# A change to a kernel

A Trainium2 kernel in Tile. Each change is traced through the code before it is run; then its result is given, and at the end why.

## The inputs

From the reference program:

~~~python
D_MODEL = 1024
BATCH = 1
SEQ = 512
DEPTH = 2
N_META = 16
CHUNK = 64
EPS = 1e-6
HG_HEADS = 4
HG_DIM = 128
HG_WIDTH = HG_HEADS * HG_DIM
RET_HEADS = 4
RET_DK = 32
RET_DV = 64
RET_QK_WIDTH = RET_HEADS * RET_DK
RET_V_WIDTH = RET_HEADS * RET_DV
ROPE_BASE = 10000.0
LRU_WIDTH = 256
LRU_BLOCKS = 4
LRU_BLOCK = LRU_WIDTH // LRU_BLOCKS
LRU_CONV = 4
LRU_C = 8.0
D_MIX = HG_WIDTH + RET_V_WIDTH + LRU_WIDTH
IN_SIZES = (HG_WIDTH, HG_WIDTH, HG_WIDTH, HG_WIDTH,
            RET_QK_WIDTH, RET_QK_WIDTH, RET_V_WIDTH, RET_V_WIDTH,
            LRU_WIDTH, LRU_WIDTH)
IN_COLS = sum(IN_SIZES)
IN_SPLITS = tuple(int(s) for s in np.cumsum(IN_SIZES)[:-1])
D_FF = 2816
FFN_CONV = 3
kernel_name = "hymba_hgrn2_retention_rglru_convffn"
_drawn_inputs = setup_inputs
def setup_inputs(seed: int = 0) -> dict:
    key = jax.random.key(seed)
    ks = jax.random.split(key, 24)
    f32 = jnp.float32
    def nrm(k, shape, scale):
        return scale * jax.random.normal(k, shape, f32)
    a_c = jax.random.uniform(ks[10], (DEPTH, LRU_WIDTH), f32, 0.9, 0.999)
    s = a_c ** (1.0 / LRU_C)
    return {
        "x": nrm(ks[0], (BATCH, SEQ, D_MODEL), 1.0),
        "meta_tokens": nrm(ks[1], (N_META, D_MODEL), 1.0),
        "norm_mix_g": 1.0 + nrm(ks[2], (DEPTH, D_MODEL), 0.02),
        "w_in": nrm(ks[3], (DEPTH, D_MODEL, IN_COLS), D_MODEL ** -0.5),
        "hg_lb_logits": nrm(ks[4], (DEPTH, HG_WIDTH), 0.1),
        "hg_norm_g": 1.0 + nrm(ks[5], (DEPTH, HG_DIM), 0.02),
        "ret_norm_g": 1.0 + nrm(ks[6], (DEPTH, RET_DV), 0.02),
        "lru_conv_w": nrm(ks[7], (DEPTH, LRU_CONV, LRU_WIDTH), LRU_CONV ** -0.5),
        "lru_conv_b": nrm(ks[8], (DEPTH, LRU_WIDTH), 0.01),
        "lru_gate_a_w": nrm(ks[9], (DEPTH, LRU_BLOCKS, LRU_BLOCK, LRU_BLOCK), LRU_BLOCK ** -0.5),
        "lru_gate_a_b": nrm(ks[11], (DEPTH, LRU_WIDTH), 0.01),
        "lru_gate_i_w": nrm(ks[12], (DEPTH, LRU_BLOCKS, LRU_BLOCK, LRU_BLOCK), LRU_BLOCK ** -0.5),
        "lru_gate_i_b": nrm(ks[13], (DEPTH, LRU_WIDTH), 0.01),
        "lru_lambda": jnp.log(s) - jnp.log1p(-s),
        "w_out": nrm(ks[14], (DEPTH, D_MIX, D_MODEL), D_MIX ** -0.5),
        "norm_ffn_g": 1.0 + nrm(ks[15], (DEPTH, D_MODEL), 0.02),
        "ffn_w_up": nrm(ks[16], (DEPTH, D_MODEL, 2 * D_FF), D_MODEL ** -0.5),
        "ffn_conv_w": nrm(ks[17], (DEPTH, FFN_CONV, 2 * D_FF), FFN_CONV ** -0.5),
        "ffn_conv_b": nrm(ks[18], (DEPTH, 2 * D_FF), 0.01),
        "ffn_w_down": nrm(ks[19], (DEPTH, D_FF, D_MODEL), D_FF ** -0.5),
        "final_norm_g": 1.0 + nrm(ks[20], (D_MODEL,), 0.02),
    }
def setup_inputs(seed=0):
    import zlib
    import numpy as np
    out = dict(_drawn_inputs(seed))
    spreads = {}
    factors = {'hg_lb_logits': 8.0,
     'hg_norm_g': 4.603,
     'ret_norm_g': 6.436,
     'lru_gate_a_b': 64.0,
     'lru_gate_i_b': 64.0,
     'norm_ffn_g': 2.734,
     'ffn_conv_b': 5.629,
     'final_norm_g': 8.699,
     'lru_conv_b': 5.655}
    for name, (base, spread) in spreads.items():
        noise = np.random.default_rng([zlib.crc32(name.encode()), seed]).standard_normal(out[name].shape)
        drawn = base * np.exp(spread * noise) if base else spread * noise
        out[name] = __import__('jax').numpy.asarray(drawn.astype(out[name].dtype))
    for name, factor in factors.items():
        out[name] = (out[name] * factor).astype(out[name].dtype)
    return out
~~~

## The kernel

This version passes the check below. Parts that the changes do not touch are left out, as marked.

~~~python
import math
from contextlib import ExitStack, nullcontext
import numpy as np
import concourse.bass as bass
import concourse.tile as tile
from concourse import mybir
from concourse._compat import with_exitstack
F32 = mybir.dt.float32
F32R = mybir.dt.float32r
I32 = mybir.dt.int32
AF = mybir.ActivationFunctionType
ALU = mybir.AluOpType
AX = mybir.AxisListType
PSUM = bass.MemoryType.PSUM
P = 128
D = 1024
KD = D // P
SEQ = 512
META = 16
T = SEQ + META
TP = 560
CH = 112
NCH = 5
DEPTH = 2
HH = 4
EPS = 1e-6
NIN = 26
NFF = 22
GROUPS = ((0, 7), (7, 14), (14, 22))
LRU_WAIT = 7.0
NORM_WAIT = 5.0
MAXH = 2
TB = 10
HP = {'h': 400, 'r': 400, 'n': 400, 'f': 400, 's': 400, 'w': 800}
RET_WAIT = 0.5
LEVEL_WAIT = 2.8
W_BT = 1.6
W_ST = 2.2
W_PV = 1.8
W_QX = 1.0
W_VC = 0.9
W_KT = 1.0
W_NH = 2.5
W_RN = 2.5
W_DIA = 0.8
W_VT = 0.5
H_WAIT = 1.5
B_WAIT = 4.0
FIRST = ('x04', 'x48', 'i', 'p', 'w', 'y08', 'w', 'w', 'k')
W_NB = 2.0
NWARM = 13
NWARM2 = 4
NWARM3 = 4
PRE0 = 0
CON_WAIT = 14.0
FIRST0 = 4
RW = CH + CH // 2
K_M1, K_M2, K_M4A, K_M4B, K_M8, K_M16A, K_M16B, NMK = 0, 56, 112, 168, 224, 280, 328, 376
HALVES = ((0, 264), (264, 264))
M_HQ, M_HF, M_HI, M_HG, M_RQ, M_RK, M_RV, M_RG, M_LX, M_LY = 0, 4, 8, 12, 16, 17, 18, 20, 22, 24
C_GMIX, C_GFFN, C_GFIN = 0, 8, 16
C_HGG, C_RETG = 24, 25
C_CW, C_CB, C_BA, C_BI = 26, 34, 36, 38
C_FW = 40
C_FB = C_FW + 3 * 2 * NFF
NPAR = C_FB + 2 * NFF
C_LAM, C_LB = 0, 2 * DEPTH
NPRE = C_LB + 4 * DEPTH
K_ID, K_CEN, K_DIAG, K_CAUS, K_KVM, K_HEAD, K_G112 = 0, 128, 256, 368, 480, 736, 740
NKON = 742
@with_exitstack
def hybrid_trunk_kernel(ctx, tc, x, w_in, w_out, w_up, w_down, par, pre_in, lru_w, kon, msk, rope, out):
    nc = tc.nc
    V, S, G, PE = nc.vector, nc.scalar, nc.gpsimd, nc.tensor
    const = ctx.enter_context(tc.tile_pool(name="const", bufs=1))
    wpool = ctx.enter_context(tc.tile_pool(name="wpool", bufs=4))
    apool = ctx.enter_context(tc.tile_pool(name="apool", bufs=8))
    tpool = ctx.enter_context(tc.tile_pool(name="tpool", bufs=1))
    ps_mm = ctx.enter_context(tc.tile_pool(name="ps_mm", bufs=4, space=PSUM))
    ps_mx = ctx.enter_context(tc.tile_pool(name="ps_mx", bufs=4, space=PSUM))
    uid = [0]
    def nm(s):
        uid[0] += 1
        return f"{s}_{uid[0]}"
    def big(tag="t", bufs=TB, shape=(P, TP), dt=F32):
        return tpool.tile(list(shape), dt, tag=tag, name=nm(tag), bufs=bufs)
    def half(tag="hs", bufs=4):
        return tpool.tile([P, 264], F32, tag=tag, name=nm(tag), bufs=bufs)
    clk = [0.0]
    live = []
    queued = []
    done = set()
    def mm(o, a, b, start=True, stop=True):
        PE.matmul(o, a, b, start=start, stop=stop)
        n = 1
        for d in b.shape[1:]:
            n *= d
        clk[0] += (n / 2400 + 0.003) if b.dtype == F32R else (4 * max(n, 64) / 2400 + 0.006)
    def tr(o, a, n=P):
        PE.transpose(o, a, ident[0:n, 0:n])
        clk[0] += 0.22
    def launch(key, gen, wait):
        queued.append([gen, clk[0] + wait, key])
    def tick():
        heads = sum(1 for m in live if m[2][0] == "h")
        for m in list(queued):
            if m[2][0] == "h":
                if heads >= MAXH:
                    continue
                heads += 1
            queued.remove(m)
            live.append(m)
        for m in list(live):
            if clk[0] >= m[1]:
                try:
                    with tc.high_priority(HP[m[2][0]]) if HP.get(m[2][0]) else nullcontext():
                        d = next(m[0])
                    m[1] = d + clk[0]
                except StopIteration:
                    live.remove(m)
                    done.add(m[2])
    def finish(key):
        while key not in done:
            clk[0] += 0.3
            tick()
    def mx():
        return ps_mx.tile([P, 512], F32, tag="mx", name=nm("mx"))
    hT = const.tile([P, KD, T], F32, tag="hT", name="hT")
    xh = const.tile([P, KD, T], F32R, tag="xh", name="xh")
    xl = const.tile([P, KD, T], F32R, tag="xl", name="xl")
    kc = const.tile([P, NKON], F32, tag="kc", name="kc")
    mk = const.tile([P, NMK], I32, tag="mk", name="mk")
    pr = [const.tile([P, NPAR], F32, tag=f"pr{l}", name=f"pr{l}") for l in range(DEPTH)]
    gw = [const.tile([P, 4, P], F32, tag=f"gw{l}", name=f"gw{l}") for l in range(DEPTH)]
    pre = const.tile([P, NPRE], F32, tag="pre", name="pre")
    mean0 = const.tile([P, 1], F32, tag="mean0", name="mean0")
    ones = const.tile([P, P], F32, tag="ones", name="ones")
    eps = const.tile([P, 1], F32, tag="eps", name="eps")
    one = const.tile([P, 1], F32, tag="one", name="one")
    neg = const.tile([P, 1], F32, tag="neg", name="neg")
    lbt = const.tile([P, 3, HH], F32, tag="lbt", name="lbt")
    lru_c = [const.tile([P, 2], F32, tag=f"lc{l}", name=f"lc{l}") for l in range(DEPTH)]
# ... lines 143 to 150 left out
    def hgrn_in(h):
        return [M_HF + h, M_HQ + h, M_HI + h]
    order_in = ([M_LX] + hgrn_in(0) + [M_LX + 1] + hgrn_in(1) + [M_RK, M_RQ, M_RV, M_RV + 1]
                + hgrn_in(2) + [M_LY, M_LY + 1] + hgrn_in(3) + [M_HG, M_RG, M_RG + 1, M_HG + 1, M_HG + 2, M_HG + 3])
    for l in range(DEPTH):
        for m in order_in:
            units.append((w_in[l, m], KD))
        for m in range(KD):
            units.append((w_out[l, m], KD))
        for g, (k0, k1) in enumerate(GROUPS):
            ups = [(w_up[l, c], KD) for j in range(k0, k1) for c in (j, NFF + j)]
            dns = [(w_down[l, m, :, a:b, :], b - a) for (a, b) in (GROUPS[g],) for m in range(KD)]
            if g > 0:
                prev = units[-KD:]
                del units[-KD:]
                units += ups[:2] + prev + ups[2:] + dns
            else:
                units += ups + dns
    raws, ready = {}, {}
    n_raw, n_prep, n_pop = [0], [0], [0]
    def fetch(upto):
        while n_raw[0] <= min(upto, len(units) - 1):
            i = n_raw[0]
            src, kn = units[i]
            r = wpool.tile([P, KD * P], F32, tag="raw", name=nm("raw"), bufs=3)
            nc.sync.dma_start(r[:, 0:kn * P].rearrange("p (k c) -> p k c", c=P), src)
            raws[i] = (r, kn)
            n_raw[0] += 1
    def prep(upto):
        while n_prep[0] <= min(upto, len(units) - 1):
            i = n_prep[0]
            fetch(i)
            r, kn = raws.pop(i)
            wh = wpool.tile([P, KD * P], F32R, tag="wh", name=nm("wh"))
            wl = wpool.tile([P, KD * P], F32R, tag="wl", name=nm("wl"))
            n = kn * P
            S.copy(wh[:, 0:n], r[:, 0:n])
            V.tensor_tensor(wl[:, 0:n], r[:, 0:n], wh[:, 0:n].bitcast(F32), op=ALU.subtract)
            ready[i] = (wh, wl)
            n_prep[0] += 1
            fetch(i + 2)
    def pop():
        i = n_pop[0]
        n_pop[0] += 1
        prep(i + 3)
        return ready.pop(i)
    def product(w, xs, t0, n, ks, ps, first, last):
        wh, wl = w
        for a, k in enumerate(ks):
            hi, lo = xs[k]
            c = slice(k * P, (k + 1) * P)
            mm(ps[:, 0:n], wh[:, c], hi[:, t0:t0 + n], start=(first and a == 0), stop=False)
            mm(ps[:, 0:n], wh[:, c], lo[:, t0:t0 + n], start=False, stop=False)
            mm(ps[:, 0:n], wl[:, c], hi[:, t0:t0 + n], start=False, stop=(last and a == len(ks) - 1))
            if a % 2 == 1:
                tick()
    def run_units(todo, xs, halves, ks=None, first=0, last=0, between=None, late=0):
        n = len(todo)
        ks = list(range(len(xs))) if ks is None else ks
        blocks = []
        i = 0
        while i < n:
            if i == 0 and first:
                b = min(first, n)
            elif last and i == n - last:
                b = last
            else:
                b = 1
            blocks.append(range(i, i + b))
            i += b
        for blk in blocks:
            ws = {}
            for hi_, (t0, cn) in enumerate(halves):
                split_k = late if (late and blk[0] == 0 and hi_ == 0) else 0
                held = {}
                for u in blk:
                    if u not in ws:
                        ws[u] = pop()
                    if len(todo[u]) > 3:
                        t0, cn = todo[u][3][hi_]
                    ps = ps_mm.tile([P, 512], F32, tag="mm", name=nm("mm"))
                    if split_k:
                        held[u] = ps
                        product(ws[u], xs, t0, cn, ks[:-split_k], ps, True, False)
                        continue
                    product(ws[u], xs, t0, cn, ks, ps, True, True)
                    if todo[u][0] is not None:
                        finish(todo[u][0])
                    todo[u][1](hi_, t0, cn, ps)
                for u in held:
                    product(ws[u], xs, t0, cn, ks[-split_k:], held[u], False, True)
                    todo[u][1](hi_, t0, cn, held[u])
                if len(blk) > 1 and between is not None:
                    between(blk, hi_)
            for u in blk:
                if todo[u][2] is not None:
                    todo[u][2]()
    def split(src, hi, lo):
        S.copy(hi, src)
        V.tensor_tensor(lo, src, hi.bitcast(F32), op=ALU.subtract)
    accs = {}
    def norm_sq(k, t0, n):
        if k in (0, KD - 1):
            a = half("acc", 2) if k == 0 else half("hs")
            accs.setdefault(t0, []).append(a)
            S.activation(a[:, 0:n], hT[:, k, t0:t0 + n], AF.Square)
            return
        a = accs[t0][0]
        sq = half("hs")
        S.activation(sq[:, 0:n], hT[:, k, t0:t0 + n], AF.Square)
        V.tensor_tensor(a[:, 0:n], a[:, 0:n], sq[:, 0:n], op=ALU.add)
    def rstd(terms, n):
        m = 2 if n <= 2 * P else 3
        w = n // m
        ps = mx()
        for a, t in enumerate(terms):
            for i in range(m):
                mm(ps[0:w, 8 * i + a:8 * i + a + 1], t[:, i * w:(i + 1) * w], mean0[:, 0:1])
        ss, sd, rs = (big("sm", 9, (P, 20)) for _ in range(3))
        V.tensor_reduce(ss[0:w, 0:m], ps[0:w, 0:8 * m].rearrange("p (i a) -> p i a", a=8)[:, :, 0:len(terms)],
                        axis=AX.X, op=ALU.add)
        S.activation(sd[0:w, 0:m], ss[0:w, 0:m], AF.Sqrt, bias=eps[0:w], scale=1.0)
        V.reciprocal(rs[0:w, 0:m], sd[0:w, 0:m])
        dg = half("dg", 2)
        V.tensor_tensor(dg[0:w, 0:n].rearrange("p (i t) -> p i t", t=w), ident[0:w, 0:w].unsqueeze(1).to_broadcast([w, m, w]),
                        rs[0:w, 0:m].unsqueeze(2).to_broadcast([w, m, w]), op=ALU.mult)
        return dg, w
    def spread(dgw, n):
        dg, w = dgw
        ps = mx()
        mm(ps[:, 0:n], ones[0:w, :], dg[0:w, 0:n])
        return ps[:, 0:n]
    def norm_rest(t0, n, emit):
        d = rstd(accs.pop(t0), n)
        yield W_NB
        rs = spread(d, n)
        for k in range(KD):
            emit(k, rs)
    def norm_emit(l, col, t0, n, k, rs):
        y = half("hs")
        V.scalar_tensor_tensor(y[:, 0:n], hT[:, k, t0:t0 + n], pr[l][:, col + k:col + k + 1], rs,
                               op0=ALU.mult, op1=ALU.mult)
        split(y[:, 0:n], xh[:, k, t0:t0 + n], xl[:, k, t0:t0 + n])
    def norm_split(l, col, t0, n):
        yield from norm_rest(t0, n, lambda k, rs: norm_emit(l, col, t0, n, k, rs))
    def norm_later(key, f, *a):
        launch(key, f(*a), NORM_WAIT if key[2] and key[0] == 'n' else 1.3)
    xs_norm = [(xh[:, k], xl[:, k]) for k in range(KD)]
    def pieces(t0, n):
        o, e = t0, t0 + n
        while o < e:
            c, q = divmod(o, CH)
            if q == 0 and e - o >= CH:
                k = (e - o) // CH
                yield c, k, 0, CH, o - t0
                o += k * CH
            else:
                m = min(CH - q, e - o)
                yield c, 1, q, m, o - t0
                o += m
    def hgrn_tiles(q0):
        d = {k: big() for k in ("P", "B", "A", "vT")}
        d["Q"] = big("rr", 3, (P, NCH, RW))
        G.memset(d["P"][:, T:TP], 1.0)
        G.memset(d["Q"][:, NCH - 1, T - (NCH - 1) * CH:CH], 0.0)
        if q0:
            G.memset(d["Q"][:, 0, 0:q0], 0.0)
        for k in ("B", "vT"):
            G.memset(d[k][:, T:TP], 0.0)
        return d
    def hgrn_evac(l, h, d):
        def f(i, t0, n, ps):
            S.activation(d["P"][:, t0:t0 + n], ps[:, 0:n], AF.Sigmoid)
            S.activation(d["B"][:, t0:t0 + n], ps[:, 0:n], AF.Sigmoid, scale=-1.0)
            if l > 0:
                S.activation(d["P"][:, t0:t0 + n], d["P"][:, t0:t0 + n], AF.Identity,
                             bias=lbt[:, 0, h:h + 1], scale=lbt[:, 1, h:h + 1])
        def q(i, t0, n, ps):
            sg = half("hs")
            S.activation(sg[:, 0:n], ps[:, 0:n], AF.Sigmoid)
            sc = lbt[:, 2, h:h + 1] if l > 0 else float(P ** -0.5)
            for c, k, o, m, at in pieces(t0, n):
                V.scalar_tensor_tensor(
                    d["Q"][:, c:c + k, o:o + m],
                    sg[:, at:at + k * m].rearrange("p (c t) -> p c t", t=m), sc,
                    ps[:, at:at + k * m].rearrange("p (c t) -> p c t", t=m), op0=ALU.mult, op1=ALU.mult)
        def v(i, t0, n, ps):
            S.copy(d["vT"][:, t0:t0 + n], ps[:, 0:n])
        return f, q, v
    def hgrn(l, h, d, on):
# ... lines 341 to 351 left out
        def mul(o, a, b):
            V.tensor_tensor(o, a, b, op=ALU.mult)
        def blocks(x, n, hb, which):
            return (x[:, :, 0:2 * n * hb].rearrange("p c (n two h) -> p c n two h", two=2, h=hb)[:, :, :, which, :])
        def decays(t, n, which):
            return t[:, :, 0:2 * n].rearrange("p c (n two) -> p c n two", two=2)[:, :, :, which]
        def grow(x, n, hb, t, which):
            o = blocks(x, n, hb, which)
            mul(o, o, decays(t, n, 1 - which).unsqueeze(3).to_broadcast([P, NCH, n, hb]))
        def scores(w):
            pp = (mx(), mx())
            for c in range(NCH):
                mm(pp[c // 3][0:CH, (c % 3) * w:(c % 3 + 1) * w], B[:, c * CH:(c + 1) * CH], rr[:, c, 0:w])
            return [(slice(0, 3), 3, pp[0][0:CH, 0:3 * w].rearrange("p (c w) -> p c w", w=w)),
                    (slice(3, 5), 2, pp[1][0:CH, 0:2 * w].rearrange("p (c w) -> p c w", w=w))]
        def put(cs, k, src, n, hb, m):
            o = blocks(sc[:, cs, :], n, hb, 1)
            V.copy_predicated(o, mk[0:CH, m:m + n * hb].rearrange("p (n h) -> p n h", h=hb).unsqueeze(1)
                              .to_broadcast([CH, k, n, hb]), src.rearrange("p c (n h) -> p c n h", h=hb))
        mul(a3, rr[:, :, 0:CH], p3)
        S.copy(rr[:, :, CH:RW].unsqueeze(3), blocks(a3, 56, 1, 1))
        yield W_DIA
        ss = scores(RW)
# ... lines 375 to 380 left out
        rr = big("rr", 3, (P, NCH, RW))
        S.copy(rr[:, :, 0:56].rearrange("p c (n h) -> p c n h", h=2), blocks(a3, 28, 2, 1))
        grow(a3, 28, 2, t2, 1)
        mul(t4, decays(t2, 28, 0), decays(t2, 28, 1))
        S.copy(rr[:, :, 112:168].rearrange("p c (n h) -> p c n h", h=4), blocks(a3, 14, 4, 1))
        mul(rr[:, :, 56:112].rearrange("p c (n h) -> p c n h", h=4), blocks(a3, 14, 4, 1),
            t2.rearrange("p c (n f) -> p c n f", f=4)[:, :, :, 1].unsqueeze(3).to_broadcast([P, NCH, 14, 4]))
        yield W_VT
        for c in range(NCH):
# ... lines 390 to 392 left out
            if c == 3:
                S.copy(vc[:, 0:4, :], pv[0:CH, :].rearrange("p (c e) -> p c e", e=P))
            if c == 4:
                S.copy(vc[:, 4, :], pv[0:CH, 0:P])
        yield LEVEL_WAIT
        ss = scores(168)
# ... lines 399 to 421 left out
        for cs, k, s_ in ss:
            put(cs, k, s_[:, :, 0:56], 7, 8, K_M8)
            put(cs, k, s_[:, :, 56:104], 3, 16, K_M16A)
            put(cs, k, s_[:, :, 104:152], 3, 16, K_M16B)
        def part(x, lo, hi, t, i):
            mul(x[:, :, lo:hi], x[:, :, lo:hi], t[:, :, i:i + 1].to_broadcast([P, NCH, hi - lo]))
        rr = big("rr", 3, (P, NCH, RW))
# ... lines 429 to 461 left out
        ss, sd, rs = (big("sm", 9, (P, 20))[0:CH] for _ in range(3))
        for o, sq, c0, k in parts:
# ... lines 464 to 472 left out
        for o, sq, c0, k in parts:
# ... lines 474 to 476 left out
        for _, sq, c0, k in parts:
# ... lines 478 to 482 left out
    def ret_evac(dst):
        def f(i, t0, n, ps):
            S.copy(dst[:, t0:t0 + n], ps[:, 0:n])
        return f
    swap = [(i + 16) % 32 for i in range(32)]
    def retention(l, kr, qr, vT, on):
# ... lines 489 to 519 left out
        R = None
        for c in range(NCH):
# ... lines 522 to 541 left out
            if c < NCH - 1:
# ... lines 543 to 549 left out
                R = Rn
# ... lines 551 to 557 left out
        sd, rs = (big("sm", 9, (P, 20))[0:CH] for _ in range(2))
        S.activation(sd, ss, AF.Sqrt, bias=eps[0:CH], scale=1.0 / 64)
        V.reciprocal(rs, sd)
        for i in range(3):
            g = 8 if i < 2 else 4
            o = osb[i][0:CH, 0:g * 64].rearrange("p (g e) -> p g e", e=64)
            V.tensor_tensor(o, o, rs[:, 8 * i:8 * i + g].unsqueeze(2).to_broadcast([CH, g, 64]), op=ALU.mult)
        yield W_RN
        for i in range(3):
            k = 2 if i < 2 else 1
            o = mx()
            for pair in range(2):
# ... lines 570 to 573 left out
            for pair in range(2):
                S.activation(on[pair][:, 2 * i * CH:2 * i * CH + n], o[:, pair * k * CH:pair * k * CH + n], AF.Copy,
                             scale=pr[l][:, C_RETG:C_RETG + 1])
    def lru_prep(l):
        lam = pre[:, C_LAM + 2 * l:C_LAM + 2 * l + 2]
        tt = const.tile([P, 5, 2], F32, tag=f"lp{l}", name=f"lp{l}")
        ng, w, z, z2, s = (tt[:, i, :] for i in range(5))
        V.tensor_scalar(ng, lam, -1.0, None, op0=ALU.mult)
        V.tensor_tensor(w, lam, ng, op=ALU.min)
        S.activation(w, w, AF.Exp)
        V.tensor_scalar(z, w, 2.0, None, op0=ALU.add)
        V.reciprocal(z, z)
        V.tensor_tensor(z, z, w, op=ALU.mult)
        V.tensor_tensor(z2, z, z, op=ALU.mult)
        V.tensor_scalar(s, z2, 1.0 / 17, 1.0 / 15, op0=ALU.mult, op1=ALU.add)
        for c in (13, 11, 9, 7, 5, 3, 1):
            V.tensor_tensor(s, s, z2, op=ALU.mult)
            V.tensor_scalar(s, s, 1.0 / c, None, op0=ALU.add)
        V.tensor_tensor(s, s, z, op=ALU.mult)
        V.tensor_scalar(ng, ng, 0.0, None, op0=ALU.max)
        V.scalar_tensor_tensor(s, s, 2.0, ng, op0=ALU.mult, op1=ALU.add)
        V.tensor_scalar(lru_c[l], s, 4.0, None, op0=ALU.mult)
    def lb_prep():
        a0, a1 = pre[:, C_LB:C_LB + 4], pre[:, C_LB + 4:C_LB + 8]
        tt = const.tile([P, 4, 4], F32, tag="lbp", name="lbp")
        m, e0, e1, r = (tt[:, i, :] for i in range(4))
        V.tensor_tensor(m, a0, a1, op=ALU.max)
        V.tensor_tensor(e0, a0, m, op=ALU.subtract)
        V.tensor_tensor(e1, a1, m, op=ALU.subtract)
        S.activation(e0, e0, AF.Exp)
        S.activation(e1, e1, AF.Exp)
        V.tensor_tensor(r, e0, e1, op=ALU.add)
        V.reciprocal(r, r)
        V.tensor_tensor(e0, e0, r, op=ALU.mult)
        V.tensor_tensor(e1, e1, r, op=ALU.mult)
        V.tensor_tensor(e1, e0, e1, op=ALU.add)
        V.tensor_tensor(lbt[:, 0, :], e1, e0, op=ALU.subtract)
        V.tensor_scalar(lbt[:, 1, :], lbt[:, 0, :], -1.0, 1.0, op0=ALU.mult, op1=ALU.add)
        V.tensor_scalar(lbt[:, 2, :], lbt[:, 1, :], float(P ** -0.5), None, op0=ALU.mult)
    def lru_evac(dst):
        def f(i, t0, n, ps):
            S.copy(dst[:, 3 + t0:3 + t0 + n], ps[:, 0:n])
        return f
    def lru(l, j, xp, on):
        p = pr[l]
        xc = big()
        cw = C_CW + 4 * j
        S.activation(xc[:, 0:T], xp[:, 3:3 + T], AF.Identity, bias=p[:, C_CB + j:C_CB + j + 1],
                     scale=p[:, cw + 3:cw + 4])
        for i in (2, 1, 0):
            V.scalar_tensor_tensor(xc[:, 0:T], xp[:, i:i + T], p[:, cw + i:cw + i + 1], xc[:, 0:T],
                                   op0=ALU.mult, op1=ALU.add)
        r, ig = big(), big()
        yield LRU_WAIT
        for (t0, n) in HALVES:
            for (dst, wi, bc) in ((r, 0, C_BA), (ig, 1, C_BI)):
                ps = mx()
                mm(ps[:, 0:n], gw[l][:, 2 * wi + j, :], xc[:, t0:t0 + n])
                S.activation(dst[:, t0:t0 + n], ps[:, 0:n], AF.Sigmoid, bias=p[:, bc + j:bc + j + 1], scale=1.0)
            yield 0.5
        th, rd = big(), big()
        S.activation(th[:, 0:T], r[:, 0:T], AF.Tanh, scale=lru_c[l][:, j:j + 1])
        V.tensor_tensor(ig[:, 0:T], ig[:, 0:T], xc[:, 0:T], op=ALU.mult)
        S.activation(r[:, 0:T], th[:, 0:T], AF.Identity, bias=one, scale=1.0)
        for (t0, n) in HALVES:
            V.reciprocal(rd[:, t0:t0 + n], r[:, t0:t0 + n])
        S.activation(th[:, 0:T], th[:, 0:T], AF.Sqrt)
        V.scalar_tensor_tensor(th[:, 0:T], th[:, 0:T], 2.0, rd[:, 0:T], op0=ALU.mult, op1=ALU.mult)
        V.tensor_tensor(th[:, 0:T], th[:, 0:T], ig[:, 0:T], op=ALU.mult)
        S.activation(rd[:, 0:T], rd[:, 0:T], AF.Identity, bias=neg, scale=2.0)
        V.tensor_tensor_scan(on[:, 0:T], rd[:, 0:T], th[:, 0:T], 0.0, op0=ALU.mult, op1=ALU.add)
    def silu_gate(on, hi, lo):
        def f(i, t0, n, ps):
            sg = half("hs")
            S.activation(sg[:, 0:n], ps[:, 0:n], AF.Sigmoid)
            V.tensor_tensor(sg[:, 0:n], sg[:, 0:n], ps[:, 0:n], op=ALU.mult)
            V.tensor_tensor(sg[:, 0:n], sg[:, 0:n], on[:, t0:t0 + n], op=ALU.mult)
            split(sg[:, 0:n], hi[:, t0:t0 + n], lo[:, t0:t0 + n])
        return f
    def gelu_gate(on, hi, lo):
        def f(i, t0, n, ps):
            y, q = half("hs"), half("hs")
            S.activation(q[:, 0:n], ps[:, 0:n], AF.Square, scale=math.sqrt(0.044715))
            V.scalar_tensor_tensor(y[:, 0:n], q[:, 0:n], 1.0, ps[:, 0:n], op0=ALU.add, op1=ALU.mult)
            S.activation(y[:, 0:n], y[:, 0:n], AF.Sigmoid, scale=2.0 * math.sqrt(2.0 / math.pi))
            V.tensor_tensor(y[:, 0:n], y[:, 0:n], ps[:, 0:n], op=ALU.mult)
            V.tensor_tensor(y[:, 0:n], y[:, 0:n], on[:, t0:t0 + n], op=ALU.mult)
            split(y[:, 0:n], hi[:, t0:t0 + n], lo[:, t0:t0 + n])
        return f
    def resid(m):
        def f(i, t0, n, ps):
            V.tensor_tensor(hT[:, m, t0:t0 + n], hT[:, m, t0:t0 + n], ps[:, 0:n], op=ALU.add)
        return f
    def layer(l):
        lastl = l == DEPTH - 1
        mg = [None] * KD
        plan = {}
        ons = [None] * KD
        def get_on(k):
            if ons[k] is None:
                ons[k] = big("on", 4, (P, T))
            return ons[k]
        def gate_evac(kind, k):
            def f(i, t0, n, ps):
                if mg[k] is None:
                    mg[k] = (apool.tile([P, T], F32R, tag="ah", name=nm("ah")),
                             apool.tile([P, T], F32R, tag="al", name=nm("al")))
                kind(get_on(k), *mg[k])(i, t0, n, ps)
            return f
        for h in range(HH):
            box = {}
            def lazy(j, h=h, box=box):
                def f(i, t0, n, ps):
                    if not box:
                        box["d"] = hgrn_tiles(14 if lastl else 0)
                        box["f"] = hgrn_evac(l, h, box["d"])
                    box["f"][j](i, t0, n, ps)
                return f
            def fin(h=h, box=box):
                def g():
                    yield from hgrn(l, h, box["d"], get_on(h))
                launch(("h", l, h), g(), H_WAIT)
            for j in range(3):
                plan[(M_HF, M_HQ, M_HI)[j] + h] = (None, lazy(j), fin if j == 2 else None)
            plan[M_HG + h] = (("h", l, h), gate_evac(silu_gate, h), None)
        rb = {}
        def keep(key, pad=0, z=0):
            def f(i, t0, n, ps):
                if key not in rb:
                    rb[key] = big()
                    if pad:
                        G.memset(rb[key][:, 0:pad], 0.0)
                    if z:
                        G.memset(rb[key][:, 0:z], 0.0)
                S.copy(rb[key][:, pad + t0:pad + t0 + n], ps[:, 0:n])
            return f
        def rfin():
            def g():
                yield 0.0
                yield from retention(l, rb["k"], rb["q"], [rb["v0"], rb["v1"]], [get_on(4), get_on(5)])
            launch(("r", l), g(), RET_WAIT)
        def lfin(j):
            def g():
                yield from lru(l, j, rb[f"x{j}"], get_on(6 + j))
            launch(("l", l, j), g(), 0.6)
        plan[M_RK], plan[M_RQ] = (None, keep("k"), None), (None, keep("q", z=14 if lastl else 0), None)
        plan[M_RV], plan[M_RV + 1] = (None, keep("v0"), None), (None, keep("v1"), rfin)
        for j in range(2):
            plan[M_LX + j] = (None, keep(f"x{j}", 3), lambda j=j: lfin(j))
            plan[M_RG + j] = (("r", l), gate_evac(silu_gate, 4 + j), None)
            plan[M_LY + j] = (("l", l, j), gate_evac(gelu_gate, 6 + j), None)
        hv = ((14, 258), (272, 256)) if lastl else HALVES
        for m in (M_RQ, M_RG, M_RG + 1, M_LY, M_LY + 1, *range(M_HQ + 1, M_HQ + HH), *range(M_HG, M_HG + HH)):
            plan[m] = (*plan[m], hv)
        run_units([plan[m] for m in order_in], xs_norm, HALVES, first=FIRST0 if l == 0 else 4)
        def resid_sq(m):
            def f(i, t0, n, ps):
                V.tensor_tensor(hT[:, m, t0:t0 + n], hT[:, m, t0:t0 + n], ps[:, 0:n], op=ALU.add)
                norm_sq(m, t0, n)
            return f
        def norm_next(blk, hi_):
            if KD - 1 in blk:
                norm_later(("n", l, hi_), norm_split, l, C_GFFN, *hv[hi_])
        run_units([(None, resid_sq(m), None) for m in range(KD)], mg, hv, ks=[0, 1, 2, 6, 7, 4, 5, 3],
                  first=4, last=4, between=norm_next)
        c0 = META if lastl else 0
        cn = T - c0
        hd = ((META, 256), (272, 256)) if lastl else HALVES
        act = {}
        def up_pair(j):
            us = {}
            def ev(key, m):
                w = C_FW + 3 * m
                def f(i, t0, n, ps):
                    if key not in us:
                        us[key] = (big(), big())
                        if c0 == 0:
                            G.memset(us[key][0][:, 0:2], 0.0)
                    u, c = us[key]
                    S.copy(u[:, 2 + t0:2 + t0 + n], ps[:, 0:n])
                    o = max(t0, c0)
                    S.activation(c[:, o - c0:t0 + n - c0], ps[:, o - t0:n], AF.Identity,
                                 bias=pr[l][:, C_FB + m:C_FB + m + 1], scale=pr[l][:, w + 2:w + 3])
                return f
            def conv(key, m):
                u, c = us[key]
                w = C_FW + 3 * m
                for i in (1, 0):
                    V.scalar_tensor_tensor(c[:, 0:cn], u[:, i + c0:i + c0 + cn], pr[l][:, w + i:w + i + 1],
                                           c[:, 0:cn], op0=ALU.mult, op1=ALU.add)
                return c
            def g_done():
                c = us["cg"] = conv("g", j)
                sg = big()
                S.activation(sg[:, 0:cn], c[:, 0:cn], AF.Sigmoid)
                V.tensor_tensor(c[:, 0:cn], c[:, 0:cn], sg[:, 0:cn], op=ALU.mult)
            def v_done():
                cv = conv("v", NFF + j)
                V.tensor_tensor(cv[:, 0:cn], cv[:, 0:cn], us["cg"][:, 0:cn], op=ALU.mult)
                ah = apool.tile([P, T], F32R, tag="ah", name=nm("ah"))
                al = apool.tile([P, T], F32R, tag="al", name=nm("al"))
                split(cv[:, 0:cn], ah[:, c0:T], al[:, c0:T])
                act[j] = (ah, al)
            return [(None, ev("g", j), g_done), (None, ev("v", NFF + j), v_done)]
        def down(g, evac, **kw):
            k0, k1 = GROUPS[g]
            run_units([(None, evac(m), None) for m in range(KD)], [act[k] for k in range(k0, k1)], hd, **kw)
        for g, (k0, k1) in enumerate(GROUPS):
            ups = [up_pair(j) for j in range(k0, k1)]
            if g == 0:
                run_units([u for p_ in ups for u in p_], xs_norm, hv, first=4)
            else:
                run_units(ups[0], xs_norm, hv)
                down(g - 1, resid)
                run_units([u for p_ in ups[1:] for u in p_], xs_norm, hv)
        def final(t0, n):
            ys = {}
            def emit(k, rs):
                if k % 2 == 0:
                    ys[0] = big("t", TB, (P, 2, 256))
                y = ys[0]
                V.scalar_tensor_tensor(y[:, k % 2, 0:n], hT[:, k, t0:t0 + n], pr[l][:, C_GFIN + k:C_GFIN + k + 1],
                                       rs, op0=ALU.mult, op1=ALU.mult)
                if k % 2 == 1:
                    nc.sync.dma_start(out[(k - 1) * P:(k + 1) * P, t0 - META:t0 - META + n]
                                      .rearrange("(j p) t -> p j t", p=P), y[:, :, 0:n])
            yield from norm_rest(t0, n, emit)
        def norm_after(blk, hi_):
            if KD - 1 not in blk:
                return
            if lastl:
                norm_later(("f", l, hi_), final, *hd[hi_])
            else:
                norm_later(("n", l + 1, hi_), norm_split, l + 1, C_GMIX, *hd[hi_])
        down(len(GROUPS) - 1, resid_sq, first=4, late=1, last=4, between=norm_after)
        if lastl:
            finish(("f", l, 1))
    with tc.manual_schedule(engines={mybir.EngineType.PE, mybir.EngineType.SP}):
        V.memset(eps, EPS)
        V.memset(one, 1.0)
        G.memset(mean0, 1.0 / D)
        G.memset(ones, 1.0)
        S.activation(neg, one, AF.Sqrt)
        V.memset(neg, -1.0)
        (a0, an), (b0, bn) = HALVES
        for w in FIRST:
            if w[0] == "x":
                k0, k1 = int(w[1]), int(w[2])
                nc.sync.dma_start(hT[:, k0:k1, a0:a0 + an], x[:, k0:k1, a0:a0 + an])
            elif w[0] == "y":
                k0, k1 = int(w[1]), int(w[2])
                nc.sync.dma_start(hT[:, k0:k1, b0:b0 + bn], x[:, k0:k1, b0:b0 + bn])
            elif w == "p":
                nc.sync.dma_start(pr[0], par[0])
            elif w == "w":
                fetch(n_raw[0])
            elif w == "i":
                nc.sync.dma_start(kc[:, 0:P], kon[:, 0:P])
            else:
                nc.sync.dma_start(kc[:, P:], kon[:, P:])
        ps = mx()
        def warm(n):
            for _ in range(n):
                PE.matmul(ps[:, 0:P], ones, ones, start=True, stop=True)
        warm(NWARM)
        with tc.high_priority(HP['w']) if HP['w'] else nullcontext():
            prep(PRE0)
        with tc.high_priority(HP['s']) if HP['s'] else nullcontext():
            terms = []
            for k in range(0, KD, 2):
                sq, tq = half("acc", 2), half("hs")
                S.activation(sq[:, 0:an], hT[:, k, a0:a0 + an], AF.Square)
                V.tensor_tensor(tq[:, 0:an], hT[:, k + 1, a0:a0 + an], hT[:, k + 1, a0:a0 + an], op=ALU.mult)
                V.tensor_tensor(tq[:, 0:an], tq[:, 0:an], sq[:, 0:an], op=ALU.add)
                terms.append(tq)
            d = rstd(terms, an)
            warm(NWARM2)
            rs = spread(d, an)
            warm(NWARM3)
            for k in range(KD):
                norm_emit(0, C_GMIX, a0, an, k, rs)
        def second_half():
            for k in range(KD):
                norm_sq(k, b0, bn)
            yield B_WAIT
            yield from norm_split(0, C_GMIX, b0, bn)
        def rest():
            yield CON_WAIT
            nc.sync.dma_start(gw[0], lru_w[0])
            nc.sync.dma_start(pre, pre_in)
            nc.sync.dma_start(mk, msk)
            for l in range(DEPTH):
                lru_prep(l)
            lb_prep()
            yield 60.0
            nc.sync.dma_start(gw[1], lru_w[1])
            nc.sync.dma_start(pr[1], par[1])
        launch(("n", 0, 1), second_half(), 0.0)
        launch(("c",), rest(), 0.0)
        for l in range(DEPTH):
            layer(l)
def _tables():
    kon = np.zeros((P, NKON), np.float64)
    kon[:, K_ID:K_ID + P] = np.eye(P)
    bd = np.kron(np.eye(2), np.ones((64, 64))) / 64
    kon[:, K_CEN:K_CEN + P] = np.eye(P) - bd
    kon[:CH, K_DIAG:K_DIAG + CH] = np.eye(CH)
    s, t = np.meshgrid(np.arange(CH), np.arange(CH), indexing="ij")
    kon[:CH, K_CAUS:K_CAUS + CH] = s <= t
    lg = np.log1p(-np.exp2(-5.0 - np.arange(4)))
    hd = np.arange(P) // 32
    g112 = np.exp(lg * CH)
    kon[:, K_KVM:K_KVM + 256] = (hd[:, None] == (np.arange(256) // 64)[None, :]) * g112[hd][:, None]
    kon[:, K_HEAD:K_HEAD + 4] = hd[:, None] == np.arange(4)[None, :]
    kon[:, K_G112] = g112[hd]
    msk = np.zeros((P, NMK), np.int32)
    t1, si = np.arange(CH), np.arange(CH)[:, None]
    def later(h, n):
        return t1[:2 * n * h][(t1[:2 * n * h] // h) % 2 == 1][None, :]
    for at, h, n in ((K_M1, 1, 56), (K_M2, 2, 28), (K_M8, 8, 7)):
        t = later(h, n)
# ... lines 895 to 910 left out
def _layout(a):
    f = {k: np.asarray(v) for k, v in a.items()}
    x = np.concatenate([f["meta_tokens"], f["x"][0]], axis=0)
    o = {"x": x.T.reshape(KD, P, T).transpose(1, 0, 2)}
    def tiles(w):
        l, k, m = w.shape
        return w.reshape(l, k // P, P, m // P, P).transpose(0, 3, 2, 1, 4)
# ... lines 918 to 921 left out
    def col(v):
        return v.reshape(-1, P).T
# ... lines 924 to 926 left out
    for l in range(DEPTH):
        p = par[l]
        p[:, C_GMIX:C_GMIX + 8] = col(f["norm_mix_g"][l])
        p[:, C_GFFN:C_GFFN + 8] = col(f["norm_ffn_g"][l])
        p[:, C_GFIN:C_GFIN + 8] = col(f["final_norm_g"])
# ... lines 932 to 942 left out
        p[:, C_FB:C_FB + 2 * NFF] = col(f["ffn_conv_b"][l])
        for wi, key in enumerate(("lru_gate_a_w", "lru_gate_i_w")):
            for b in range(4):
                q = (b % 2) * 64
# ... lines 947 to 950 left out
_INS = ["x", "w_in", "w_out", "w_up", "w_down", "par", "pre", "lru_w", "kon", "msk", "rope"]
def kernel(**inputs):
# ... lines 953 to 957 left out
    for name in _INS:
        a = np.ascontiguousarray(laid[name])
        arrays[f"in_{name}_dram"] = a
        args.append(nc.dram_tensor(f"in_{name}_dram", a.shape, mybir.dt.from_np(a.dtype), kind="ExternalInput").ap())
    args.append(nc.dram_tensor("out_0_dram", (D, SEQ), F32, kind="ExternalOutput").ap())
    with tile.TileContext(nc) as tc:
        hybrid_trunk_kernel(tc, *args)
    r = _run(nc, [arrays], core_ids=[0])
# ... lines 966 to 968 left out
~~~

## The check

Each version is built for the chip and then run in the instruction-level simulator with its race detector on. The run must end, and the outputs must be finite and agree with the reference within bounds. A version can fail by a data race, a semaphore race, a deadlock, NaN or inf, wrong values, a read of memory that it has not written, or a refusal by the build. The simulator fills memory that was never written with NaN and refuses most reads of bytes that still belong to an earlier tile. Tile gives a tile its slot at its first write; tiles of one tag take their slots in the order in which the code first writes them, while other ready work may be reordered; a deadlock over slots is found when the kernel is built.

## Change 1, to the kernel above

~~~diff
--- before.py
+++ after.py
@@ -46,7 +46,7 @@
 W_VT = 0.5
 H_WAIT = 1.5
 B_WAIT = 4.0
-FIRST = ('x04', 'x48', 'i', 'p', 'w', 'y08', 'w', 'w', 'k')
+FIRST = ('x04', 'x48', 'w', 'i', 'p', 'w', 'y08', 'w', 'k')
 W_NB = 2.0
 NWARM = 13
 NWARM2 = 4
@@ -54,6 +54,7 @@
 PRE0 = 0
 CON_WAIT = 14.0
 FIRST0 = 4
+JOINT = 2
 RW = CH + CH // 2
 K_M1, K_M2, K_M4A, K_M4B, K_M8, K_M16A, K_M16B, NMK = 0, 56, 112, 168, 224, 280, 328, 376
 HALVES = ((0, 264), (264, 264))
@@ -204,7 +205,7 @@
             mm(ps[:, 0:n], wl[:, c], hi[:, t0:t0 + n], start=False, stop=(last and a == len(ks) - 1))
             if a % 2 == 1:
                 tick()
-    def run_units(todo, xs, halves, ks=None, first=0, last=0, between=None, late=0):
+    def run_units(todo, xs, halves, ks=None, first=0, last=0, between=None, late=0, joint=0):
         n = len(todo)
         ks = list(range(len(xs))) if ks is None else ks
         blocks = []
@@ -223,7 +224,18 @@
             for hi_, (t0, cn) in enumerate(halves):
                 split_k = late if (late and blk[0] == 0 and hi_ == 0) else 0
                 held = {}
+                if joint and blk[0] == 0 and hi_ == 0:
+                    for u in blk[:joint]:
+                        ws[u] = pop()
+                        held[u] = ps_mm.tile([P, 512], F32, tag="mm", name=nm("mm"))
+                    for a, k in enumerate(ks):
+                        for u in held:
+                            product(ws[u], xs, t0, cn, [k], held[u], a == 0, a == len(ks) - 1)
+                    for u in held:
+                        todo[u][1](hi_, t0, cn, held[u])
                 for u in blk:
+                    if u in held:
+                        continue
                     if u not in ws:
                         ws[u] = pop()
                     if len(todo[u]) > 3:
@@ -237,7 +249,7 @@
                     if todo[u][0] is not None:
                         finish(todo[u][0])
                     todo[u][1](hi_, t0, cn, ps)
-                for u in held:
+                for u in held if split_k else ():
                     product(ws[u], xs, t0, cn, ks[-split_k:], held[u], False, True)
                     todo[u][1](hi_, t0, cn, held[u])
                 if len(blk) > 1 and between is not None:
@@ -725,7 +737,7 @@
         hv = ((14, 258), (272, 256)) if lastl else HALVES
         for m in (M_RQ, M_RG, M_RG + 1, M_LY, M_LY + 1, *range(M_HQ + 1, M_HQ + HH), *range(M_HG, M_HG + HH)):
             plan[m] = (*plan[m], hv)
-        run_units([plan[m] for m in order_in], xs_norm, HALVES, first=FIRST0 if l == 0 else 4)
+        run_units([plan[m] for m in order_in], xs_norm, HALVES, first=FIRST0 if l == 0 else 4, joint=0 if l else JOINT)
         def resid_sq(m):
             def f(i, t0, n, ps):
                 V.tensor_tensor(hT[:, m, t0:t0 + n], hT[:, m, t0:t0 + n], ps[:, 0:n], op=ALU.add)
@@ -836,25 +848,79 @@
             for _ in range(n):
                 PE.matmul(ps[:, 0:P], ones, ones, start=True, stop=True)
         warm(NWARM)
-        with tc.high_priority(HP['w']) if HP['w'] else nullcontext():
-            prep(PRE0)
-        with tc.high_priority(HP['s']) if HP['s'] else nullcontext():
+        ws = []
+        def cut(i):
+            fetch(i)
+            r, kn = raws.pop(i)
+            wh = wpool.tile([P, KD * P], F32R, tag="wh", name=nm("wh"))
+            wl = wpool.tile([P, KD * P], F32R, tag="wl", name=nm("wl"))
+            ready[i] = (wh, wl)
+            n_prep[0] = i + 1
+            ws.append((r, wh, wl))
+        def hi(i, *hs):
+            r, wh, wl = ws[i]
+            for a in hs:
+                S.copy(wh[:, a[0] * P:a[1] * P], r[:, a[0] * P:a[1] * P])
+        def lo(i, *hs):
+            r, wh, wl = ws[i]
+            for a in hs:
+                V.tensor_tensor(wl[:, a[0] * P:a[1] * P], r[:, a[0] * P:a[1] * P],
+                                wh[:, a[0] * P:a[1] * P].bitcast(F32), op=ALU.subtract)
+        def sq_s(k):
+            t = half("acc", 2)
+            S.activation(t[:, 0:an], hT[:, k, a0:a0 + an], AF.Square)
+            return t
+        def sq_v(k):
+            t = half("hs")
+            V.tensor_tensor(t[:, 0:an], hT[:, k, a0:a0 + an], hT[:, k, a0:a0 + an], op=ALU.mult)
+            return t
+        def add(a, b):
+            V.tensor_tensor(a[:, 0:an], a[:, 0:an], b[:, 0:an], op=ALU.add)
+        ya, ys = {}, {}
+        def scale(k):
+            ya[k] = half("hs")
+            V.scalar_tensor_tensor(ya[k][:, 0:an], hT[:, k, a0:a0 + an], pr[0][:, C_GMIX + k:C_GMIX + k + 1], rs,
+                                   op0=ALU.mult, op1=ALU.mult)
+            S.copy(xh[:, k, a0:a0 + an], ya[k][:, 0:an])
+        def rem(k):
+            V.tensor_tensor(xl[:, k, a0:a0 + an], ya[k][:, 0:an], xh[:, k, a0:a0 + an].bitcast(F32), op=ALU.subtract)
+        with tc.manual_schedule(engines={mybir.EngineType.Activation, mybir.EngineType.DVE}):
             terms = []
-            for k in range(0, KD, 2):
-                sq, tq = half("acc", 2), half("hs")
-                S.activation(sq[:, 0:an], hT[:, k, a0:a0 + an], AF.Square)
-                V.tensor_tensor(tq[:, 0:an], hT[:, k + 1, a0:a0 + an], hT[:, k + 1, a0:a0 + an], op=ALU.mult)
-                V.tensor_tensor(tq[:, 0:an], tq[:, 0:an], sq[:, 0:an], op=ALU.add)
-                terms.append(tq)
+            for k in (0, 4):
+                s0, v0 = sq_s(k), sq_v(k + 1)
+                s1, v1 = sq_s(k + 2), sq_v(k + 3)
+                add(v0, s0)
+                add(v1, s1)
+                terms += [v0, v1]
+            H0, H1 = (0, 4), (4, 8)
+            for i in range(4):
+                cut(i)
+            hi(0, (0, 8))
+            lo(0, (0, 8))
+            hi(1, H0)
             d = rstd(terms, an)
+            hi(1, H1)
+            lo(1, H0)
             warm(NWARM2)
             rs = spread(d, an)
             warm(NWARM3)
-            for k in range(KD):
-                norm_emit(0, C_GMIX, a0, an, k, rs)
-        def second_half():
+            scale(0)
+            scale(1)
+            rem(0)
+            lo(1, H1)
+            for k in range(2, KD):
+                scale(k)
+                rem(k - 1)
+                if k == 3:
+                    hi(2, (0, 8))
+            rem(KD - 1)
+            hi(3, (0, 8))
+            lo(2, (0, 8))
             for k in range(KD):
                 norm_sq(k, b0, bn)
+                if k == 1:
+                    lo(3, (0, 8))
+        def second_half():
             yield B_WAIT
             yield from norm_split(0, C_GMIX, b0, bn)
         def rest():
~~~

### Trace

1. The diff, hunk by hunk.
 - `FIRST`: one `'w'` moves before `'i'`. It touches the SP order, tag `raw` and `kc`.
 - `JOINT = 2`: a constant.
 - `run_units` gains `joint`: two `mm` PSUM tiles are filled k by k, with `held` and `ws`.
 - The held loop runs only when `split_k`.
 - `layer(0)` passes `joint=JOINT`.
 - The opening becomes a manual order for Activation and DVE: `cut`, `hi`, `lo`, `sq_s`, `sq_v`, `scale`, `rem`. Tags are `raw`, `wh`, `wl`, `acc`, `hs`, `sm`, `dg`, `mx`.
 - `norm_sq` for the second half moves out of `second_half`, which now begins with `yield B_WAIT`.

2. `FIRST`. Three `'w'` entries call `fetch(n_raw[0])`, so raws 0, 1, 2 are issued and `n_raw` is 3. `kc[:, 0:P]` and `pr[0]` are still loaded before `rstd` and `scale` read them. The order changes only arrival times.

3. `raw` has 3 slots and `cut(3)` calls `fetch(3)` before any `hi` is written in the code. Does this lock? Raw 3 needs raw 0 released by `hi(0)` and `lo(0)`. Those sit on ACT and DVE and depend only on raw 0's DMA, which is ahead on SP. Nothing they need lies behind raw 3's DMA, so no cycle forms.

4. `wh` and `wl` have 4 slots. First writes go 0, 1, 2, 3 in both tags. Halves (0,4) and (4,8) cover all 1024 columns of unit 1, and the others are written whole. `n_prep` is 4, so `pop()` for unit 0 calls `prep(3)`, which does nothing. `pop()` for unit 1 prepares unit 4, which waits for unit 0's last product. That copy is emitted after the manual ACT/DVE region ends.

5. Could fixed ACT and DVE orders lock over `hs` or `acc`?
 - `acc`: s0 and s2 fill two slots. s4 waits for `add(v0, s0)`, which is ahead on DVE. The next pair behaves alike, and `norm_sq(0)` takes a slot freed by an earlier add.
 - `hs`: four `sq_v` tiles fill the slots, and the PE reads of `rstd` free them. ya4 needs ya0, which is freed by `rem(0)`, earlier on DVE than `scale(4)`. The square for k=1 needs ya4, freed by `rem(4)`, also earlier. Square k=7 stays until the second `rstd`, leaving three slots.
 No cycle appears.

6. Do the new names shadow anything? `product` assigns its own `hi, lo`, `run_units` its own `ws`, and `silu_gate` takes parameters. `scale` reads `rs` after it is assigned. Nothing printed breaks.

7. Joint accumulation. For a=0, `product(..., [k], held[u], True, False)` starts each tile, and a=7 stops it. Units 0 and 1 use separate `ps_mm` tiles, therefore separate banks. The Trainium skill's page on PSUM says a `first_mm` clears bits only over its own bank and quadrants, so interleaving two banks keeps both sums. Units 0 and 1 are `M_LX` and `M_HF`, whose plan entries have no fourth field and no finish key. In half 1 `held` is empty again, so they run normally.

8. Who writes `xh[:, k, 264:528]` before half 1 reads it? Only `second_half`, through `norm_split`, writes it before that read in layer 0. It is emitted only by `tick()`, and no `finish(("n", 0, 1))` exists. Emission therefore depends on `clk`.
 Cost of one k: 3 matmuls × (264/2400 + 0.003) = 0.339. Two k cost 0.678, a unit 2.712. Let the launch time be 0.

9. Version before the change. `tick()` follows every second k.
 - Tick at 0.678: squares are emitted and the generator yields 4.0, due 4.678.
 - Tick at 4.746: `rstd` runs. With n=264, m=3, two terms give 6 matmuls × (4·64/2400 + 0.006) = 0.676. Clock 5.422, due 7.422.
 - Ticks at 6.10, 6.78, 7.456: the last emits `spread` and all eight `norm_emit`.
 Half 0 ends beyond 11.5, so the writes precede half 1's reads.

10. After the change. Does the joint loop tick? It calls `product` with `[k]`, so `a` inside `product` is only 0 and `if a % 2 == 1` never holds. Sixteen calls advance the clock to 5.424 with no tick.
 - Unit 2, after two k: the first tick, at 6.102. It makes the generator live and `next` returns `B_WAIT`. Due 10.102.
 - Ticks at 6.780, 7.458, 8.136, then unit 3's 8.814 and 9.492: not due.
 - Tick at 10.170: `rstd` runs and the clock reaches 10.846. It yields `W_NB` = 2.0, due 12.846.
 - Last tick of half 0, at 11.524: not due.
 The other queued generator, `rest`, returns `CON_WAIT` and issues no matmul. The evacuations and `pop()` advance no clock, and `between` is None.

11. Half 1 now begins with unit 0, t0=264. k=0 and k=1 read `hi[:, 264:528]` and `lo[:, 264:528]`, then a tick at 12.202 is not due. k=2 and k=3 are emitted too. The tick at 12.880 finally emits `spread` and the writes to `xh` and `xl`. Thus 12 matmuls reading columns 264..527 of k=0..3 stand before any write of them. The opening writes only `a0:a0+an`, columns 0..263. Tile can order only the accesses as traced, so the later writes become writes after those reads. Rounding cannot rescue this, since the due time 12.846 exceeds the half's end 11.524 by 1.3.

12. Could the left-out lines 143 to 150 write `xh`? They end in the unit list's setup, and the kernel before the change needed no such write. They are unseen and nothing is claimed on them. Parts of `hgrn`, `retention`, `_layout`, `_tables` and `kernel` are also left out and do not bear on this order.

13. Weighing. Slots, joint PSUM sums and weight cuts close. The missing ticks delay the second-half norm past its readers on every schedule, because PE order and trace order are fixed. The forecast is a matmul reading never-written columns of `xh` and `xl`. Those bytes hold the simulator's NaN fill, so NaN is the downstream sign, while the unwritten read comes first.

Verdict before the run: it reads memory that it has not written, or goes out of bounds (chance of passing: 4 in 100).

### Result

The version read memory that it had not written, or went out of bounds.

~~~text
RuntimeError: Attempt to read data for sbuf tensor xh_74 (id: 7) accessed memory that's uninitialized
~~~

## Trying a fix

Steps 10 and 11 found this fault: `xh_74` in the message is the tile `xh`, read by half 1 in columns 264 to 527. The joint loop must supply the eight missing `tick()` calls; placed there, they leave `B_WAIT`, `W_NB` and the k-by-k order alone.

~~~diff
--- before.py
+++ after.py
@@ -232,4 +232,5 @@
                         for u in held:
                             product(ws[u], xs, t0, cn, [k], held[u], a == 0, a == len(ks) - 1)
+                        tick()
                     for u in held:
                         todo[u][1](hi_, t0, cn, held[u])
~~~

Two products of one k cost 0.678, so the first tick sets the due time 4.678. The tick at 4.746 runs `rstd` and brings the clock to 5.422; the tick at 7.456, in unit 2, emits all the writes, well before half 1. The new risk is `rstd` between open joint sums, but it uses an `mx` tile in its own bank, and its squares depend on nothing behind it. A fault hidden later in the run is the main remaining doubt. Chance of passing: 90 in 100.

The patched version passed the check.

The run confirms that ticks once per k restore the order; the patched version was not run on a chip. The patch cures the fault and keeps the k-by-k sums, both fixed engine orders and the new `FIRST`, though no run tested those hunks alone. It still rests on clock constants: no printed `finish` names any `("n", l, hi_)` key, so a `finish(("n", 0, 1))` before half 1 of layer 0's first block would be firmer (not tried). The same call is not ready for every half: `("n", 0, 0)` is never launched before the first block, so a wait for it there would never return, and the FFN norm of layer 0 reuses `("n", 0, 1)`, which `done` would already hold, so a later `finish` would not wait. Later norms would need keys of their own.

## Why change 1 failed

Tile orders accesses as the code emits them, so a write that a generator emits after its reader cannot supply that read. Before the change, the ticks inside `product` over all k protected these columns, through clock constants rather than an explicit wait.

By the code, a chip would be harmed as well: those matmuls would multiply whatever bytes SBUF held (not run).

The trace in hindsight. Steps 10 and 11 decided it, and their clock values recount correctly. One step is false in a side claim. Step 3 says `hi(0)` and `lo(0)` "depend only on raw 0's DMA"; in the fixed ACT and DVE orders they also stand behind the squares and adds, which need the `x04` and `x48` loads of `hT`. Those loads are earlier on SP, so its finding of no cycle stands. The patched version, which keeps the same slots, manual order and PSUM interleaving, settles the doubts of steps 3, 4, 5 and 7 for the simulator only. Step 12 names left-out lines without resting on them. No second fault showed.

To carry over. When a change restructures a loop whose calls also advance deferred generators, count the `tick()` calls that remain and compare the generator's due time with the first read of what it writes, especially where no `finish` guards that read.
